# A change to a kernel

A Trainium2 kernel in Tile for eight cores. Each change is traced through the code before it is run; then its result is given, and at the end why.

## The inputs

From the reference program:

~~~python
D_MODEL = 2048
BATCH = 1
SEQ = 256
DEPTH = 1
D_MIX = D_MODEL
D_GMLP = D_MIX // 2
GMLP_GROUPS = 8
GMLP_GROUP_DIM = D_GMLP // GMLP_GROUPS
GMLP_CHUNK = 128
D_MLSTM = D_MIX - D_GMLP
MLSTM_HEADS = 4
MLSTM_HEAD_DIM = D_MLSTM // MLSTM_HEADS
MLSTM_CHUNK = 128
CONV_WIDTH = 4
PEER_HEADS = 8
PEER_N_KEYS = 128
PEER_N_EXPERTS = PEER_N_KEYS * PEER_N_KEYS
PEER_QUERY_DIM = 256
PEER_HALF_DIM = PEER_QUERY_DIM // 2
PEER_TOPK = 16
PEER_TOKEN_BLOCK = 128
N_MOD = 6
EPS = 1e-6
IN_COLS = 2 * D_GMLP + 4 * D_MLSTM + 2 * MLSTM_HEADS
IN_SPLITS = (D_GMLP, 2 * D_GMLP, 2 * D_GMLP + 2 * D_MLSTM,
             2 * D_GMLP + 3 * D_MLSTM, 2 * D_GMLP + 4 * D_MLSTM)
kernel_name = "hybrid_gmlp_mlstm_peer_block"
_drawn_inputs = setup_float32
def setup_float32(seed: int = 0) -> dict:
    key = jax.random.key(0)
    ks = jax.random.split(key, 24)
    nrm = jax.random.normal
    D, H, dh = D_MODEL, MLSTM_HEADS, MLSTM_HEAD_DIM
    b_gates = jnp.concatenate(
        [0.1 * nrm(ks[6], (DEPTH, H)),
         jnp.linspace(3.0, 6.0, H)[None, :] + 0.1 * nrm(ks[7], (DEPTH, H))], axis=-1)
    return {
        "x": nrm(ks[0], (BATCH, SEQ, D)),
        "c": nrm(ks[1], (BATCH, D)),
        "ada_w": nrm(ks[2], (DEPTH, D, N_MOD * D)) * (0.5 * D ** -0.5),
        "ada_b": 0.02 * nrm(ks[3], (DEPTH, N_MOD * D)),
        "norm_mix_g": 1.0 + 0.02 * nrm(ks[4], (DEPTH, D)),
        "w_in": nrm(ks[5], (DEPTH, D, IN_COLS)) * D ** -0.5,
        "b_gates": b_gates,
        "conv_w": nrm(ks[8], (DEPTH, CONV_WIDTH, 2 * D_MLSTM)) * CONV_WIDTH ** -0.5,
        "conv_b": 0.02 * nrm(ks[9], (DEPTH, 2 * D_MLSTM)),
        "gmlp_norm_g": 1.0 + 0.02 * nrm(ks[10], (DEPTH, GMLP_GROUPS, GMLP_GROUP_DIM)),
        "gmlp_w_spatial": nrm(ks[11], (DEPTH, GMLP_GROUPS, GMLP_CHUNK, GMLP_CHUNK)) * (0.5 * GMLP_CHUNK ** -0.5),
        "gmlp_b_spatial": 1.0 + 0.02 * nrm(ks[12], (DEPTH, GMLP_GROUPS, GMLP_CHUNK)),
        "mlstm_norm_g": 1.0 + 0.02 * nrm(ks[13], (DEPTH, H, dh)),
        "w_out": nrm(ks[14], (DEPTH, D_MIX, D)) * D_MIX ** -0.5,
        "norm_ffn_g": 1.0 + 0.02 * nrm(ks[15], (DEPTH, D)),
        "peer_w_query": nrm(ks[16], (DEPTH, D, PEER_HEADS * PEER_QUERY_DIM)) * D ** -0.5,
        "peer_sub_keys_1": nrm(ks[17], (DEPTH, PEER_N_KEYS, PEER_HALF_DIM)) * PEER_HALF_DIM ** -0.5,
        "peer_sub_keys_2": nrm(ks[18], (DEPTH, PEER_N_KEYS, PEER_HALF_DIM)) * PEER_HALF_DIM ** -0.5,
        "peer_expert_down": nrm(ks[19], (DEPTH, PEER_N_EXPERTS, D)) * D ** -0.5,
        "peer_expert_up": nrm(ks[20], (DEPTH, PEER_N_EXPERTS, D)) * PEER_HEADS ** -0.5,
        "final_norm_g": 1.0 + 0.02 * nrm(ks[21], (D,)),
    }
def setup_float32(seed=0):
    import zlib
    import numpy as np
    out = dict(_drawn_inputs(seed))
    spreads = {}
    factors = {'ada_b': 2.924,
     'norm_mix_g': 8.0,
     'conv_b': 200.0,
     'gmlp_norm_g': 64.0,
     'gmlp_b_spatial': 24.904,
     'mlstm_norm_g': 200.0,
     'norm_ffn_g': 50.392,
     'final_norm_g': 7.368,
     'conv_w': 8.0}
    for name, (base, spread) in spreads.items():
        noise = np.random.default_rng([zlib.crc32(name.encode()), seed]).standard_normal(out[name].shape)
        drawn = base * np.exp(spread * noise) if base else spread * noise
        out[name] = __import__('jax').numpy.asarray(drawn.astype(out[name].dtype))
    for name, factor in factors.items():
        out[name] = (out[name] * factor).astype(out[name].dtype)
    return out
def setup_inputs():
    return {k: jnp.asarray(v).astype(jnp.bfloat16) for k, v in setup_float32(0).items()}
~~~

## The kernel

This version passes the check below. Parts that the changes do not touch are left out, as marked.

~~~python
import concourse.bass as bass
from concourse import mybir
F32 = mybir.dt.float32
BF = mybir.dt.bfloat16
U32 = mybir.dt.uint32
A = mybir.AluOpType
AF = mybir.ActivationFunctionType
X = mybir.AxisListType.X
GROUPS = [list(range(8))]
EPS = 1e-6
def input_shard_spec():
    eight = ("core_a", "core_b", "hbm")
    return {
        "w_out": (None, None, eight),
        "peer_w_query": (None, None, eight),
        "peer_expert_down": (None, eight, None),
        "peer_expert_up": (None, eight, None),
        "gmlp_norm_g": (None, eight, None),
        "gmlp_w_spatial": (None, eight, None, None),
        "gmlp_b_spatial": (None, eight, None),
    }
def kernel(tc, ins, outs):
# ... lines 23 to 30 left out
    ET = mybir.EngineType
    order_cm = tc.manual_schedule(engines={ET.PE, ET.DVE, ET.Activation, ET.Pool})
    order_cm.__enter__()
    persist = tc.tile_pool(name="persist", bufs=1)
    P = persist.__enter__()
    stg_cm = tc.tile_pool(name="stg", bufs=4)
    STG = stg_cm.__enter__()
    ps_cm = tc.tile_pool(name="ps", bufs=6, space=bass.MemoryType.PSUM)
    PS = ps_cm.__enter__()
    tp_cm = tc.tile_pool(name="tp", bufs=2, space=bass.MemoryType.PSUM)
    TP = tp_cm.__enter__()
    def acc():
        return PS.tile([128, 512], F32, name="acc", tag="acc")
    def tpb():
        return TP.tile([128, 1024], BF, name="tpt", tag="tpt")
    mid_cm = tc.tile_pool(name="mid", bufs=1)
    M = mid_cm.__enter__()
    ph1_cm = tc.tile_pool(name="ph1", bufs=1)
    P1 = ph1_cm.__enter__()
    SYNC = mybir.DependencyInfo(mybir.DependencyClass.Sync, mybir.DependencyReason.DATA)
    chain = []
    def bulk(out, in_, depth=4):
        d = nc.sync.dma_start(out=out, in_=in_)
        if len(chain) >= depth:
            tc.add_manual_dep(d.ins, chain[-depth].ins.name, SYNC, reason="bounded loads in flight")
        chain.append(d)
        return d
    dma = nc.sync.dma_start
    gdma = nc.gpsimd.dma_start
    vec = M.tile([32, 128], BF, name="vec")
    vec2 = M.tile([34, 128], BF, name="vec2")
# ... lines 62 to 64 left out
    x_sb = P1.tile([128, 2, 2048], BF, name="x_sb", tag="xh")
# ... lines 66 to 69 left out
    for q in range(4):
        t = STG.tile([128, 4, 2, 256], BF, name="ada", tag="dn")
# ... lines 72 to 74 left out
    ones_f = P.tile([128, 128], F32, name="ones_f")
    nc.gpsimd.memset(ones_f[:], 1.0)
    id_f = P.tile([128, 128], F32, name="id_f")
    nc.gpsimd.affine_select(out=id_f[:], in_=ones_f[:], pattern=[[-1, 128]], compare_op=A.is_equal, fill=0.0,
                            base=0, channel_multiplier=1)
    id_b = P.tile([128, 128], BF, name="id_b")
    nc.vector.tensor_copy(id_b[:], id_f[:])
    nhalf = P.tile([128, 2], F32, name="nhalf")
    nc.vector.memset(nhalf[:], -0.5)
    ones_row = M.tile([1, 256], F32, name="ones_row")
    nc.vector.memset(ones_row[:], 1.0)
    neg_row = M.tile([1, 128], F32, name="neg_row")
# ... lines 87 to 90 left out
    WG8 = P1.tile([128, 16, 8], BF, name="WG8")
# ... lines 92 to 96 left out
    gdma(out=vec2[28:32, :],
         in_=ins["conv_b"][0].rearrange("(a n) -> a n", a=2)[:, ds(ghd * 256, 256)].rearrange("a (h q) -> a h q", q=128))
    gdma(out=vec2[32:34, :], in_=ins["norm_ffn_g"][0][ds(gpid * 256, 256)].rearrange("(h q) -> h q", q=128))
    bgt = M.tile([1, 2], BF, name="bgt")
    gdma(out=bgt[:, 0:1], in_=ins["b_gates"][0:1, ds(ghd, 1)])
    gdma(out=bgt[:, 1:2], in_=ins["b_gates"][0:1, ds(ghd + 4, 1)])
    WQ = P1.tile([128, 16, 256], BF, name="WQ")
    WK = P1.tile([128, 16, 256], BF, name="WK")
    WV = P1.tile([128, 16, 256], BF, name="WV")
    WU = P1.tile([128, 16, 128], BF, name="WU")
    WVG = P1.tile([128, 16, 128], BF, name="WVG")
    WO = P1.tile([128, 16, 128], BF, name="WO")
    def wload(W, off, n):
        for q in range(4):
            bulk(W[:, 4 * q:4 * q + 4, :], w_in[:, 4 * q:4 * q + 4, ds(off, n)])
    bulk(WG8[:], w_in[:, :, 6144:6152])
    wload(WQ, hd * 256 + 2048, 256)
    wload(WK, hd * 256 + 3072, 256)
# ... lines 115 to 118 left out
    ada2 = P.tile([128, 4, 16, 256], BF, name="ada2", tag="dT1")
    wout = P.tile([128, 16, 256], BF, name="wout", tag="wo")
    wqt = P.tile([128, 16, 258], BF, name="wq", tag="wq")
    wq = wqt[:].rearrange("p a b -> p (a b)")[:, 0:4096].rearrange("p (a b) -> p a b", a=16)
    for j in range(4):
        for q in range(4):
            bulk(ada2[:, j, 4 * q:4 * q + 4, :], ada_v[:, 4 * q:4 * q + 4, j + 2, ds(pid * 256, 256)])
        if j == 1:
            for q in range(4):
                bulk(wout[:, 4 * q:4 * q + 4, :],
                     ins["w_out"][0].rearrange("(k p) n -> p k n", p=128)[:, 4 * q:4 * q + 4, :])
    for q in range(4):
        bulk(wq[:, 4 * q:4 * q + 4, :], ins["peer_w_query"][0].rearrange("(k p) n -> p k n", p=128)[:, 4 * q:4 * q + 4, :])
    down_v = ins["peer_expert_down"][0].rearrange("(b p) d -> b p d", p=128)
    up_v = ins["peer_expert_up"][0].rearrange("(b p) d -> p b d", p=128)
    mall = M.tile([128, 8, 4], F32, name="mall")
    yall = P.tile([128, 2, 8, 256], BF, name="yall", tag="ya")
    sfall = P.tile([128, 8, 2], F32, name="sfall")
    xse = P.tile([128, 16, 130], F32, name="xse", tag="xa")
# ... lines 138 to 140 left out
    sq_junk = M.tile([128, 256], BF, name="sq_junk")
    xr = P1.tile([128, 16, 256], F32, name="xr", tag="xr")
    xj = xr[:].rearrange("p a b -> p (a b)").bitcast(BF)
    ssx = M.tile([128, 3], F32, name="ssx")
    nc.scalar.activation(xj[:, 0:2048], x_sb[:, 0, :], AF.Square, accum_out=ssx[:, 0:1])
    nc.vector.scalar_tensor_tensor(xj[:, 2048:3200], x_sb[:, 1, 0:1152], 1.0, x_sb[:, 1, 0:1152], A.mult, A.mult,
                                   accum_out=ssx[:, 1:2])
    nc.scalar.activation(xj[:, 3200:4096], x_sb[:, 1, 1152:2048], AF.Square, accum_out=ssx[:, 2:3])
    nc.vector.tensor_add(ssx[:, 1:2], ssx[:, 1:2], ssx[:, 2:3])
    rx = M.tile([128, 2], F32, name="rx")
    def rsqrt_mean(dst, src, n):
        nc.vector.tensor_scalar(dst, src, 1.0 / n, EPS, A.mult, A.add)
        nc.gpsimd.tensor_tensor(dst, dst, nhalf[:, 0:dst.shape[1]], A.pow)
    def bcast_cols(cols, name, pool):
        p = acc()
        for i in range(2):
            d = pool.tile([128, 128], F32, name=name + "d%d" % i, tag="bd%d" % i)
            nc.vector.tensor_scalar_mul(d[:], ones_f[:], cols[:, i:i + 1])
            nc.tensor.matmul(p[:, i * 128:(i + 1) * 128], lhsT=d[:], rhs=id_f[:], start=True, stop=True)
        r = pool.tile([128, 256], F32, name=name)
        nc.vector.tensor_copy(r[:], p[:, 0:256])
        return r
    rsqrt_mean(rx[:], ssx[:, 0:2], 2048.0)
    tv = tpb()
    nc.tensor.transpose(tv[:, 0:32], vec[:], id_b[0:32, 0:32])
    vT = M.tile([128, 32], F32, name="vT")
    nc.vector.tensor_copy(vT[:], tv[:, 0:32])
    cth = M.tile([128, 16], F32, name="cth")
    nc.scalar.activation(cth[:], vT[:, 0:16], AF.Tanh, scale=0.5)
    csil = M.tile([128, 16], F32, name="csil")
    nc.vector.tensor_scalar(csil[:], cth[:], 0.5, 0.5, A.mult, A.add)
    nc.vector.tensor_mul(csil[:], csil[:], vT[:, 0:16])
    chl = M.tile([128, 16, 2], BF, name="chl")
    nc.vector.tensor_copy(chl[:, :, 0], csil[:])
    nc.vector.tensor_sub(chl[:, :, 1], csil[:], chl[:, :, 0])
    wsp = M.tile([128, 128], BF, name="wsp")
    gdma(out=wsp[:], in_=ins["gmlp_w_spatial"][0, 0])
    x_own = M.tile([128, 2, 256], BF, name="x_own")
    gdma(out=x_own[:], in_=ins["x"][0].rearrange("(i p) d -> p i d", p=128)[:, :, ds(gpid * 256, 256)])
    keys = M.tile([128, 2, 128], BF, name="keys")
    gdma(out=keys[:, 0, :], in_=ins["peer_sub_keys_1"][0])
    gdma(out=keys[:, 1, :], in_=ins["peer_sub_keys_2"][0])
    def xgroup(g):
        t = tpb()
        for kk in range(4):
            k = 4 * g + kk
            for i in range(2):
                nc.tensor.transpose(t[:, kk * 256 + i * 128:kk * 256 + (i + 1) * 128],
                                    x_sb[:, i, k * 128:(k + 1) * 128], id_b[:])
        return t
    def xscale(g, t):
        nc.vector.tensor_tensor(xr[:, 4 * g:4 * g + 4, :], t[:].rearrange("p (a b) -> p a b", a=4),
                                rxb[:, None, :].to_broadcast([128, 4, 256]), A.mult)
# ... lines 194 to 198 left out
    for k in range(16):
        for m in range(4):
            nc.tensor.matmul(mp1[:, 2 * m:2 * m + 2], lhsT=ada1[k // 4][:, k % 4, m // 2, (m % 2) * 128:(m % 2 + 1) * 128],
                             rhs=chl[:, k, :], start=(k == 0 and m == 0), stop=(k == 15), skip_group_check=True)
    t2_ = xgroup(2)
    xscale(1, t1_)
    tv2 = tpb()
    nc.tensor.transpose(tv2[:, 0:34], vec2[:], id_b[0:34, 0:34])
    wT = M.tile([128, 34], F32, name="wT")
    nc.vector.tensor_copy(wT[:], tv2[:, 0:34])
    mod1 = M.tile([128, 4], F32, name="mod1")
# ... lines 210 to 216 left out
    gg_bc = M.tile([128, 128], BF, name="gg_bc")
    gdma(out=gg_bc[:], in_=ins["gmlp_norm_g"][0, 0:1, :].partition_broadcast(128))
    gb_bc = M.tile([128, 128], BF, name="gb_bc")
    gdma(out=gb_bc[:], in_=ins["gmlp_b_spatial"][0, 0:1, :].partition_broadcast(128))
    mg_bc = M.tile([128, 128], BF, name="mg_bc")
    mg_flat = ins["mlstm_norm_g"].rearrange("a h d -> a (h d)")
    gdma(out=mg_bc[:], in_=mg_flat[:, ds(gpid * 128, 128)].partition_broadcast(128))
    fg_bc = P.tile([128, 256], BF, name="fg_bc")
    gdma(out=fg_bc[:], in_=ins["final_norm_g"].rearrange("(a n) -> a n", a=1)[:, ds(gpid * 256, 256)].partition_broadcast(128))
    maskadd = M.tile([128, 256], F32, name="maskadd")
    nc.gpsimd.memset(maskadd[:], 0.0)
    nc.gpsimd.affine_select(out=maskadd[:], in_=maskadd[:], pattern=[[1, 256]], compare_op=A.is_ge, fill=-1e30,
                            base=0, channel_multiplier=-1)
    nc.gpsimd.affine_select(out=wsp[:], in_=wsp[:], pattern=[[-1, 128]], compare_op=A.is_ge, fill=0.0, base=0,
                            channel_multiplier=1)
    iota_b = M.tile([128, 128], BF, name="iota_b")
    nc.gpsimd.iota(iota_b[:], pattern=[[1, 128]], base=0, channel_multiplier=0, allow_small_or_imprecise_dtypes=True)
    iota16 = P.tile([128, 16], F32, name="iota16")
    nc.gpsimd.iota(iota16[:], pattern=[[1, 16]], base=0, channel_multiplier=0, allow_small_or_imprecise_dtypes=True)
    loc16 = P.tile([128, 16], BF, name="loc16")
    gdma(out=loc16[:], in_=iota_b[:, ds(gpid * 16, 16)])
    txo = tpb()
    for j in range(2):
        for i in range(2):
            nc.tensor.transpose(txo[:, j * 256 + i * 128:j * 256 + (i + 1) * 128], x_own[:, i, j * 128:(j + 1) * 128],
                                id_b[:])
    xoT = P.tile([128, 2, 256], F32, name="xoT")
    nc.scalar.copy(xoT[:].rearrange("p a b -> p (a b)"), txo[:, 0:512])
    tk = tpb()
    for j in range(2):
        nc.tensor.transpose(tk[:, j * 128:(j + 1) * 128], keys[:, j, :], id_b[:])
    keysT = P.tile([128, 2, 128], BF, name="keysT")
    nc.scalar.copy(keysT[:].rearrange("p a b -> p (a b)"), tk[:, 0:256])
    am = M.tile([128, 8, 2], F32, name="am")
    nc.vector.tensor_scalar_add(am[:], mall[:, :, 2:4], 1.0)
    nc.vector.tensor_mul(am[:], am[:], vT[:, 16:32].rearrange("p (a b) -> p a b", b=2))
    h = P1.tile([128, 16, 256], BF, name="h", tag="xh")
    for k in range(16):
        c, j = k // 2, k % 2
        if k % 5 in (0, 2, 4):
            nc.vector.tensor_scalar(h[:, k, :], xr[:, k, :], am[:, c, j:j + 1], mall[:, c, j:j + 1], A.mult, A.add)
        else:
            nc.scalar.activation(h[:, k, :], xr[:, k, :], AF.Identity, bias=mall[:, c, j:j + 1],
                                 scale=am[:, c, j:j + 1])
    def projT(dst, W, col):
        for k in range(16):
            nc.tensor.matmul(dst, lhsT=W[:, k, col], rhs=h[:, k, :], start=(k == 0), stop=(k == 15))
    def projN(dst, W, i):
        for k in range(16):
            nc.tensor.matmul(dst, lhsT=h[:, k, i * 128:(i + 1) * 128], rhs=W[:, k, :], start=(k == 0), stop=(k == 15))
    post = P1.tile([128, 4096], F32, name="post", tag="xr")
    used = [0]
    def carve(n, rows=128):
        r = post[0:rows, used[0]:used[0] + n]
        used[0] += n
        return r
    pQ = acc()
    projT(pQ[:, 0:256], WQ, slice(0, 128))
    pG = acc()
    for i in range(2):
        for k in range(16):
            nc.tensor.matmul(pG[:, i * 8:(i + 1) * 8], lhsT=h[:, k, i * 128:(i + 1) * 128], rhs=WG8[:, k, :],
                             start=(k == 0), stop=(k == 15))
    g4 = M.tile([128, 4], F32, name="g4")
    nc.vector.tensor_copy(g4[:].rearrange("p (a b) -> p a b", b=1),
                          pG[:, 0:16].rearrange("p (a b) -> p a b", b=4)[:, :, ds(vhd, 1)])
    projT(pQ[:, 256:512], WQ, slice(128, 256))
    pR = acc()
    for i in range(2):
        for z in range(2):
            nc.tensor.matmul(pR[0:1, z * 256 + i * 128:z * 256 + (i + 1) * 128], lhsT=g4[:, 2 * i + z:2 * i + z + 1],
                             rhs=id_f[:], start=True, stop=True)
    pK = acc()
    projT(pK[:, 0:256], WK, slice(0, 128))
    projT(pK[:, 256:512], WK, slice(128, 256))
    pV = acc()
    projN(pV[:, 0:256], WV, 0)
    projN(pV[:, 256:512], WV, 1)
    bgf = M.tile([1, 2], F32, name="bgf")
# ... lines 296 to 303 left out
    qk = M.tile([128, 4, 256], BF, name="qk")
    cva = [carve(256) for _ in range(4)]
    thb = [carve(256) for _ in range(2)]
    def qsrc(m):
        return (pQ if m < 2 else pK)[:, (m % 2) * 256:(m % 2) * 256 + 256]
    def conv_id(m):
        nc.scalar.activation(cva[m], qsrc(m), AF.Identity, bias=wT[:, 28 + m:29 + m], scale=wT[:, 24 + m:25 + m])
    def conv_tap(m):
        for sft in range(1, 4):
            w = wT[:, 12 + 4 * (3 - sft) + m:13 + 4 * (3 - sft) + m]
            nc.vector.scalar_tensor_tensor(cva[m][:, sft:], qsrc(m)[:, 0:256 - sft], w, cva[m][:, sft:], A.mult, A.add)
# ... lines 315 to 325 left out
    vm = M.tile([128, 2, 257], BF, name="vm")
# ... lines 327 to 341 left out
    rcol = M.tile([128, 4], F32, name="rcol")
    nc.vector.tensor_copy(rcol[:], pM[:, 256:260])
    emn = M.tile([128, 2], F32, name="emn")
    nc.scalar.activation(emn[:], rcol[:, 2:4], AF.Exp)
    Wt = M.tile([128, 384], F32, name="Wt")
# ... lines 347 to 362 left out
    vg = M.tile([128, 2, 128], F32, name="vg")
    so = M.tile([128, 2, 128], F32, name="so")
    ssv = M.tile([128, 2], F32, name="ssv")
# ... lines 366 to 369 left out
    Pt = M.tile([128, 3, 128], BF, name="Pt")
# ... lines 371 to 373 left out
    uT = M.tile([128, 256], F32, name="uT")
    nc.scalar.activation(uT[:], pU[:, 0:256], AF.Gelu)
    rsqrt_mean(ssv[:], ssv[:], 128.0)
    vn = M.tile([128, 2, 128], BF, name="vn")
# ... lines 378 to 381 left out
    wspT = M.tile([128, 128], BF, name="wspT")
# ... lines 383 to 391 left out
    def mod2_matmul(j):
        for k in range(16):
            for hh in range(2):
                m = 2 * j + hh
                nc.tensor.matmul(mp2[:, 2 * m:2 * m + 2], lhsT=ada2[:, j, k, hh * 128:(hh + 1) * 128],
                                 rhs=chl[:, k, :], start=(j == 0 and k == 0 and hh == 0), stop=(k == 15),
                                 skip_group_check=True)
    mod2_matmul(0)
    mod2_matmul(1)
    ssn = M.tile([128, 2], F32, name="ssn")
    den = M.tile([128, 2], F32, name="den")
    fac = M.tile([128, 2], F32, name="fac")
    for i in range(2):
        s1 = slice(i, i + 1)
        nc.scalar.activation(den[:, s1], pA[i][:, 256:257], AF.Abs)
        nc.scalar.activation(sq_junk[:, 0:256], pA[i][:, 0:256], AF.Square, accum_out=ssn[:, s1])
    nc.vector.tensor_tensor(den[:], den[:], emn[:], A.max)
    nc.vector.scalar_tensor_tensor(den[:], den[:], EPS, den[:], A.mult, A.mult)
    nc.vector.scalar_tensor_tensor(fac[:], ssn[:], 1.0 / 256.0, den[:], A.mult, A.add)
    nc.gpsimd.tensor_tensor(fac[:], fac[:], nhalf[:], A.pow)
    yT = [P.tile([128, 256], BF, name="yT%d" % z) for z in range(2)]
    ygt = M.tile([128, 2, 128], F32, name="ygt")
    nc.vector.tensor_tensor(ygt[:], pm[:, 0:256].rearrange("p (a b) -> p a b", a=2),
                            gb_bc[:, None, :].to_broadcast([128, 2, 128]), A.add)
    nc.vector.tensor_mul(yT[0][:], ygt[:].rearrange("p a b -> p (a b)"), uT[:])
    cc.remote_dma_broadcast_einops(yall[:, 0], yT[0][:], remote_sem=cc.sems[1], repeat="R p f -> S p R f")
    nc.vector.tensor_scalar_mul(fac[:], fac[:], 0.5)
    ym = M.tile([128, 2, 128], BF, name="ym")
    ty = tpb()
    for i in range(2):
        s1 = slice(i, i + 1)
        nc.vector.scalar_tensor_tensor(ym[:, i, :], pA[i][:, ds(vhalf * 128, 128)], fac[:, s1], so[:, i, :], A.mult, A.mult)
        nc.tensor.transpose(ty[:, i * 128:(i + 1) * 128], ym[:, i, :], id_b[:])
    y1_ready = nc.vector.tensor_copy(yT[1][:], ty[:, 0:256])
    cc.remote_dma_broadcast_einops(yall[:, 1], yT[1][:], remote_sem=cc.sems[2], repeat="R p f -> S p R f")
    for z in range(2):
        cc.wait_inc(cc.sems[1 + z], 16, acquire=[yall[:, z]])
    mod2_matmul(2)
    px = [acc(), acc()]
    def outproj(z):
        for jj in range(2):
            for kk in range(8):
                nc.tensor.matmul(px[jj][:, 0:256], lhsT=wout[:, z * 8 + kk, jj * 128:(jj + 1) * 128],
                                 rhs=yall[:, z, kk, :], start=(z == 0 and kk == 0), stop=(z == 1 and kk == 7))
    outproj(0)
    mod2_matmul(3)
    mod2 = P.tile([128, 8], F32, name="mod2")
    nc.vector.tensor_reduce(mod2[:], mp2[:, 0:16].rearrange("p (m z) -> p m z", z=2), X, A.add)
    nc.vector.tensor_add(mod2[:], mod2[:], wT[:, 4:12])
    af2 = P.tile([128, 2], F32, name="af2")
# ... lines 442 to 446 left out
    for cm in (ph1_cm, mid_cm):
        cm.__exit__(None, None, None)
    ph2_cm = tc.tile_pool(name="ph2", bufs=1, reuse_waits="tile")
    P2 = ph2_cm.__enter__()
    x2 = xoT
    x2sq = P2.tile([128, 2, 256], BF, name="x2sq", tag="sq")
    ones_c = P2.tile([128, 1], BF, name="ones_c")
    nc.vector.memset(ones_c[:], 1.0)
    msg = P2.tile([128, 2, 129], F32, name="msg", tag="pl")
    pss = acc()
    for j in range(2):
        nc.vector.scalar_tensor_tensor(x2[:, j, :], px[j][:, 0:256], mod2[:, j:j + 1], xoT[:, j, :],
                                       A.mult, A.add)
        nc.scalar.activation(x2sq[:, j, :], x2[:, j, :], AF.Square)
    nc.scalar.activation(msg[:, 0, 0:128].bitcast(BF), x2[:, 0, :], AF.Identity, scale=af2[:, 0:1])
    nc.vector.tensor_scalar_mul(msg[:, 1, 0:128].bitcast(BF), x2[:, 1, :], af2[:, 1:2])
    for i in range(2):
        for j in range(2):
            nc.tensor.matmul(pss[:, i:i + 1], lhsT=x2sq[:, j, i * 128:(i + 1) * 128], rhs=ones_c[:],
                             start=(j == 0), stop=(j == 1))
    x_ready = nc.vector.tensor_copy(msg[:, :, 128], pss[:, 0:2])
    cc.remote_dma_broadcast_einops(xse[:, :, 1:130], msg[:], remote_sem=cc.sems[4],
                                   repeat="R p j f -> S p (R j) f")
    cc.wait_inc(cc.sems[4], 16, acquire=[xse[:, :, 1:130]])
    cc_cm.__exit__(None, None, None)
    xb = xse[:].bitcast(BF)
    sfv = sfall[:].rearrange("p a b -> p (a b)")
    nc.vector.tensor_copy(xb[:, :, 0], sfv)
    nc.vector.tensor_sub(xb[:, :, 1], sfv, xb[:, :, 0])
    downT = [P.tile([128, 16, 1024], BF, name="downT%d" % z, tag="dT%d" % z) for z in range(2)]
    up = P2.tile([128, 16, 2048], BF, name="up")
    dns = {}
    def load(b):
        dns[b] = STG.tile([128, 2048], BF, name="dn", tag="dn")
        for z in range(2):
            d = bulk(dns[b][:, z * 1024:(z + 1) * 1024], down_v[b][:, z * 1024:(z + 1) * 1024], 3)
            if (b, z) == (0, 0):
                tc.add_manual_dep(d.ins, y1_ready.ins.name, SYNC, reason="behind the exchange")
            if (b, z) == (4, 0):
                tc.add_manual_dep(d.ins, x_ready.ins.name, SYNC, reason="behind the exchange")
    def load_up(q):
        bulk(up[:, q, :], up_v[:, q, :], 3)
    def tr(b, engs):
        dn = dns[b]
        for hh in range(2):
            t = tpb()
            for kk in range(8):
                k = hh * 8 + kk
                nc.tensor.transpose(t[:, kk * 128:(kk + 1) * 128], dn[:, k * 128:(k + 1) * 128], id_b[:])
            dstv = downT[b // 8][:, hh * 8:(hh + 1) * 8, (b % 8) * 128:(b % 8 + 1) * 128]
            srcv = t[:].rearrange("p (a b) -> p a b", a=8)
            if engs[hh] == "v":
                nc.vector.tensor_copy(dstv, srcv)
            else:
                nc.scalar.copy(dstv, srcv)
        if 3 < b:
            load_up(b - 4)
        if b + 4 < 16:
            load(b + 4)
        if b == 15:
            for q in range(12, 16):
                load_up(q)
    gel = P.tile([128, 16, 256], BF, name="gel", tag="ya")
    pre = P2.tile([128, 2, 256], F32, name="pre")
    bE = P2.tile([128, 16], F32, name="bE")
    pes = {}
    def fp(b):
        pe_ = acc()
        for k in range(16):
            nc.tensor.matmul(pe_[:, 0:258], lhsT=downT[b // 8][:, k, (b % 8) * 128:(b % 8 + 1) * 128], rhs=xb[:, k, 0:258],
                             start=(k == 0), stop=(k == 15))
        pes[b] = pe_
    def fe(b):
        pe_ = pes[b]
        nc.vector.tensor_reduce(bE[:, b:b + 1], pe_[:, 0:2], X, A.add)
        nc.vector.tensor_tensor(pre[:, b % 2, :], pe_[:, 2:258], rfb[:], A.mult)
        nc.scalar.activation(gel[:, b, :], pre[:, b % 2, :], AF.Gelu, bias=bE[:, b:b + 1])
    for b in range(4):
        load(b)
    px2 = acc()
    for i in range(2):
        for j in range(2):
            nc.tensor.transpose(px2[:, i * 256 + j * 128:i * 256 + (j + 1) * 128], x2[:, j, i * 128:(i + 1) * 128],
                                id_f[:])
    x2t = P2.tile([128, 2, 256], F32, name="x2t")
    nc.scalar.copy(x2t[:].rearrange("p a b -> p (a b)"), px2[:])
    gfb = bcast_cols(mod2[:, 6:8], "gfb", P2)
    for b in range(4):
        tr(b, "va")
    rf = P2.tile([128, 2], F32, name="rf")
    nc.vector.tensor_reduce(rf[:], xse[:, :, 129].rearrange("p (r j) -> p j r", j=2), X, A.add)
    rsqrt_mean(rf[:], rf[:], 2048.0)
    pq = [acc(), acc()]
    qT = P2.tile([128, 2, 256], BF, name="qT")
    sqc = P2.tile([128, 2], F32, name="sqc")
    sqb = P2.tile([128, 2, 128], BF, name="sqb")
    for j in range(2):
        for k in range(16):
            nc.tensor.matmul(pq[j][:, 0:258], lhsT=wq[:, k, j * 128:(j + 1) * 128], rhs=xb[:, k, 0:258],
                             start=(k == 0), stop=(k == 15))
        nc.vector.tensor_copy(qT[:, j, :], pq[j][:, 2:258])
        nc.vector.tensor_reduce(sqc[:, j:j + 1], pq[j][:, 0:2], X, A.add)
        nc.vector.tensor_scalar_mul(sqb[:, j, :], ones_f[:], sqc[:, j:j + 1])
    tr(4, "aa")
    pk = acc()
    for j in range(2):
        nc.tensor.matmul(pk[:, j * 128:(j + 1) * 128], lhsT=sqb[:, j, :], rhs=keysT[:, j, :], start=True, stop=True)
    sqk = P2.tile([128, 256], F32, name="sqk", tag="sq")
    nc.scalar.copy(sqk[:], pk[:, 0:256])
    Ss = []
    for i in range(2):
        ps_ = acc()
        for j in range(2):
            nc.tensor.matmul(ps_[:, j * 128:(j + 1) * 128], lhsT=qT[:, j, i * 128:(i + 1) * 128], rhs=keysT[:, j, :],
                             start=True, stop=True)
        S = P2.tile([128, 2, 128], F32, name="S", tag="S%d" % i)
        nc.vector.scalar_tensor_tensor(S[:].rearrange("p a b -> p (a b)"), ps_[:, 0:256], rf[:, i:i + 1], sqk[:],
                                       A.mult, A.add)
        Ss.append(S)
    rfb = bcast_cols(rf, "rfb", P2)
    pick = P2.tile([128, 2, 48], F32, name="pick")
    rc = P.tile([128, 2, 2, 8, 128], BF, name="rc", tag="wo")
    fa = P.tile([128, 2, 8, 129], F32, name="fa", tag="wq")
    pall = P2.tile([128, 3, 256], BF, name="pall", tag="pl")
    cc_cm = tc.collective(replica_groups=GROUPS, sems=7,
                          shared_outs=[pall[:], rc[:, 0, 0], rc[:, 0, 1], rc[:, 1, 0], rc[:, 1, 1], fa[:, 0], fa[:, 1]])
    cc = cc_cm.__enter__()
    def topk(i):
        S = Ss[i]
        v = P2.tile([128, 2, 16], F32, name="v%d" % i)
        ix = P2.tile([128, 2, 16], U32, name="ix%d" % i)
# ... lines 578 to 588 left out
        ixf = P2.tile([128, 2, 16], F32, name="ixf%d" % i)
        nc.gpsimd.tensor_copy(ixf[:], ix[:])
        cand = P2.tile([128, 16, 16], F32, name="cand%d" % i)
        nc.vector.tensor_tensor(cand[:], v[:, 0, :, None].to_broadcast([128, 16, 16]),
                                v[:, 1, None, :].to_broadcast([128, 16, 16]), A.add)
        yield
        cf = cand[:].rearrange("p a b -> p (a b)")
        tv_ = P2.tile([128, 16], F32, name="tv%d" % i)
        tpos = P2.tile([128, 16], U32, name="tpos%d" % i)
# ... lines 598 to 607 left out
        ngm = P2.tile([128, 1], F32, name="ngm%d" % i)
        nc.vector.tensor_scalar_mul(ngm[:], tv_[:, 0:1], -0.5)
        yield
        ex = P2.tile([128, 16], F32, name="ex%d" % i)
        nc.scalar.activation(ex[:], tv_[:], AF.Tanh, bias=ngm[:], scale=0.5)
        ab = P2.tile([128, 2, 16], U32, name="ab%d" % i)
# ... lines 614 to 617 left out
        abf = P2.tile([128, 2, 16], F32, name="abf%d" % i)
        nc.vector.tensor_copy(abf[:], ab[:])
        yield
        eq = P2.tile([128, 2, 16, 16], BF, name="eq%d" % i)
        nc.vector.tensor_tensor(eq[:], abf[:, :, :, None].to_broadcast([128, 2, 16, 16]),
                                iota16[:, None, None, :].to_broadcast([128, 2, 16, 16]), A.is_equal)
        yield
        nc.vector.tensor_tensor(eq[:], eq[:], ixf[:, :, None, :].to_broadcast([128, 2, 16, 16]), A.mult)
        yield
        nc.vector.tensor_reduce(pick[:, i, 0:32].rearrange("p (a b) -> p a b", a=2), eq[:], X, A.add)
        yield
        exd = P2.tile([128, 16], F32, name="exd%d" % i)
        nc.vector.tensor_scalar(exd[:], ex[:], -1.0, 1.0, A.mult, A.add)
        yield
        nc.vector.reciprocal(exd[:], exd[:])
        yield
        gs = P2.tile([128, 1], F32, name="gs%d" % i)
        nc.vector.scalar_tensor_tensor(ex[:], ex[:], 1.0, exd[:], A.add, A.mult, accum_out=gs[:])
        yield
        nc.vector.reciprocal(gs[:], gs[:])
# ... lines 638 to 640 left out
    tops = [topk(0), topk(1)]
    def pump(n):
        for _ in range(n):
            for g in tops:
                next(g, None)
    for b in range(3):
        fp(b)
        tr(b + 5, "aa")
        pump(6)
    for b in range(3, 6):
        fe(b - 3)
        fp(b)
        pump(100 if b == 5 else 6)
        tr(b + 5, "aa")
    pp = [acc(), acc()]
    pmsg = P2.tile([16, 3, 256], BF, name="pmsg")
    for z in range(3):
        for i in range(2):
            dst = pp[0][0:16, z * 256 + i * 128:z * 256 + (i + 1) * 128] if z < 2 else pp[1][0:16, i * 128:(i + 1) * 128]
            nc.tensor.transpose(dst, pick[:, i, z * 16:(z + 1) * 16], id_f[:])
    nc.vector.tensor_copy(pmsg[:, 0:2, :].rearrange("p a b -> p (a b)"), pp[0][0:16, :])
    nc.vector.tensor_copy(pmsg[:, 2, :], pp[1][0:16, 0:256])
    cc.remote_dma_broadcast_einops(pall[:].rearrange("p a b -> p (a b)"), pmsg[:].rearrange("p a b -> p (a b)"),
                                   remote_sem=cc.sems[0], repeat="R p f -> S (R p) f")
    cc.wait_inc(cc.sems[0], 16, acquire=[pall[:]])
    fe(3)
    fe(4)
    fp(6)
    fe(5)
    tr(11, "aa")
    fp(7)
    fe(6)
    tr(12, "aa")
    fe(7)
    oh1s = {}
    o2s = {}
    def first_onehot(i):
        tsl = slice(i * 128, (i + 1) * 128)
        if i == 0:
            oh1s[i] = P2.tile([128, 16, 128], BF, name="oh10")
        else:
            oh1s[i] = P.tile([128, 16, 128], BF, name="oh11", tag="xa")
        oh1 = oh1s[i]
        for e in range(16):
            nc.vector.tensor_scalar(oh1[:, e, :], pall[:, 0, tsl], loc16[:, e:e + 1], None, A.is_equal)
        nc.vector.tensor_tensor(oh1[:], oh1[:], pall[:, 2, None, tsl].to_broadcast([128, 16, 128]), A.mult)
    def second_onehot(i, e0, e1):
        if i not in o2s:
            o2s[i] = P.tile([128, 128, 128], BF, name="oh2%d" % i, tag="dT%d" % i)
        for e in range(e0, e1):
            eng = nc.gpsimd if e % 6 == 5 else nc.vector
            eng.tensor_scalar(o2s[i][:, e, :], pall[:, 1, i * 128:(i + 1) * 128], float(e), None, A.is_equal)
    act = gel
    pgs = {}
    def gates(i, ch):
        pg = acc()
        for tt in range(32):
            t = ch * 32 + tt
            nc.tensor.matmul(pg[:, tt * 16:(tt + 1) * 16], lhsT=o2s[i][:, :, t], rhs=oh1s[i][:, :, t], start=True,
                             stop=True)
        pgs[i, ch] = pg
    def mask(i, ch, b0, b1):
        t0 = i * 128 + ch * 32
        nc.vector.tensor_tensor(act[:, b0:b1, t0:t0 + 32],
                                pgs[i, ch][:].rearrange("p (t i) -> p i t", i=16)[:, b0:b1, :],
                                gel[:, b0:b1, t0:t0 + 32], A.mult)
    first_onehot(0)
    cuts = [0, 32, 64, 96, 128]
    for b in range(8, 12):
        fp(b)
        second_onehot(0, cuts[b - 8], cuts[b - 7])
        fe(b)
        if b < 11:
            tr(b + 5, "aa")
    for ch in range(4):
        fp(12 + ch)
        gates(0, ch)
        fe(12 + ch)
        mask(0, ch, 0, 12)
    for ch in range(4):
        mask(0, ch, 12, 16)
    fmsg = [P2.tile([128, 129], F32, name="fmsg%d" % i) for i in range(2)]
    ybs, pys = {}, {}
    def second(i, n):
        if i not in ybs:
            ybs[i] = STG.tile([128, 2, 8, 128], BF, name="ybi", tag="dn")
        py = acc()
        for b in range(16):
            nc.tensor.matmul(py[:].rearrange("p (c q) -> p c q", c=8), lhsT=act[:, b, i * 128:(i + 1) * 128],
                             rhs=up[:, b, :].rearrange("p (c n q) -> p n c q", c=8, n=4)[:, n], start=(b == 0),
                             stop=(b == 15))
        dst = ybs[i][:, n // 2, :, (n % 2) * 64:(n % 2 + 1) * 64]
        if n % 2 == 0 or i == 0:
            nc.scalar.copy(dst, py[:].rearrange("p (c q) -> p c q", c=8))
        else:
            nc.vector.tensor_copy(dst, py[:].rearrange("p (c q) -> p c q", c=8))
    def send_y(i, hf):
        cc.remote_dma_broadcast_einops(rc[:, i, hf], ybs[i][:, hf], remote_sem=cc.sems[1 + 2 * i + hf],
                                       rearrange="R p S f -> S p R f")
        cc.wait_inc(cc.sems[1 + 2 * i + hf], 16, acquire=[rc[:, i, hf]])
    x3s = [P2.tile([128, 256], F32, name="x3%d" % i, tag="S%d" % i) for i in range(2)]
    fss = [P2.tile([128, 2], F32, name="fss%d" % i) for i in range(2)]
    def sum_y(i, hf):
        pr = acc()
        sl = slice(hf * 128, (hf + 1) * 128)
        for r in range(8):
            nc.tensor.matmul(pr[:, 0:128], lhsT=id_b[:], rhs=rc[:, i, hf, r, :], start=(r == 0), stop=(r == 7))
        x3 = x3s[i]
        nc.vector.tensor_tensor(x3[:, sl], pr[:, 0:128], gfb[:, sl], A.mult)
        nc.vector.tensor_add(x3[:, sl], x3[:, sl], x2t[:, i, sl])
        x3j = P2.tile([128, 256], F32, name="x3j", tag="pl")
        nc.scalar.activation(x3j[:, sl], x3[:, sl], AF.Square, accum_out=fss[i][:, hf:hf + 1])
        nc.vector.tensor_mul(fmsg[i][:, hf * 64:(hf + 1) * 64].bitcast(BF), x3[:, sl], fg_bc[:, sl])
    def send_x(i):
        nc.vector.tensor_add(fmsg[i][:, 128:129], fss[i][:, 0:1], fss[i][:, 1:2])
        cc.remote_dma_broadcast_einops(fa[:, i], fmsg[i][:], remote_sem=cc.sems[5 + i], repeat="R p f -> S p R f")
        cc.wait_inc(cc.sems[5 + i], 16, acquire=[fa[:, i]])
    def last(i):
        ro = P2.tile([128, 1], F32, name="ro%d" % i)
        nc.vector.tensor_reduce(ro[:], fa[:, i, :, 128], X, A.add)
        rsqrt_mean(ro[:], ro[:], 2048.0)
        ob = STG.tile([128, 8, 256], BF, name="ob", tag="dn")
        nc.vector.tensor_scalar_mul(ob[:], fa[:, i, :, 0:128].bitcast(BF), ro[:])
        dma(out=out[0].rearrange("(i p) d -> i p d", p=128)[i], in_=ob[:].rearrange("p a b -> p (a b)"))
    first_onehot(1)
    second_onehot(1, 0, 40)
    second(0, 0)
    second_onehot(1, 40, 80)
    second(0, 1)
    send_y(0, 0)
    second_onehot(1, 80, 128)
    second(0, 2)
    gates(1, 0)
    gates(1, 1)
    second(0, 3)
    mask(1, 0, 0, 16)
    mask(1, 1, 0, 16)
    send_y(0, 1)
    gates(1, 2)
    gates(1, 3)
    mask(1, 2, 0, 16)
    mask(1, 3, 0, 16)
    second(1, 0)
    sum_y(0, 0)
    sum_y(0, 1)
    send_x(0)
    second(1, 1)
    send_y(1, 0)
    second(1, 2)
    last(0)
    second(1, 3)
    send_y(1, 1)
    sum_y(1, 0)
    sum_y(1, 1)
    send_x(1)
    last(1)
    cc_cm.__exit__(None, None, None)
    for cm in (ph2_cm, tp_cm, ps_cm, stg_cm, persist):
        cm.__exit__(None, None, None)
    order_cm.__exit__(None, None, None)
~~~

## The check

Each version is built for the chip and then run in the instruction-level simulator with its race detector on. The run must end, and the outputs must be finite and agree with the reference within bounds. A version can fail by a data race, a semaphore race, a deadlock, NaN or inf, wrong values, a read of memory that it has not written, or a refusal by the build. The simulator fills memory that was never written with NaN and refuses most reads of bytes that still belong to an earlier tile. Tile gives a tile its slot at its first write; tiles of one tag take their slots in the order in which the code first writes them, while other ready work may be reordered; a deadlock over slots is found when the kernel is built.

## Change 1, to the kernel above

~~~diff
--- before.py
+++ after.py
@@ -127,10 +127,16 @@
             for q in range(4):
                 bulk(wout[:, 4 * q:4 * q + 4, :],
                      ins["w_out"][0].rearrange("(k p) n -> p k n", p=128)[:, 4 * q:4 * q + 4, :])
-    for q in range(4):
-        bulk(wq[:, 4 * q:4 * q + 4, :], ins["peer_w_query"][0].rearrange("(k p) n -> p k n", p=128)[:, 4 * q:4 * q + 4, :])
+    def load_wq(q):
+        return bulk(wq[:, 4 * q:4 * q + 4, :],
+                    ins["peer_w_query"][0].rearrange("(k p) n -> p k n", p=128)[:, 4 * q:4 * q + 4, :])
+    load_wq(0)
     down_v = ins["peer_expert_down"][0].rearrange("(b p) d -> b p d", p=128)
     up_v = ins["peer_expert_up"][0].rearrange("(b p) d -> p b d", p=128)
+    def warm(n):
+        w = acc()
+        for _ in range(n):
+            nc.tensor.matmul(w[:, 0:256], lhsT=id_b[:], rhs=ones_f[:].bitcast(BF), start=True, stop=True)
     mall = M.tile([128, 8, 4], F32, name="mall")
     yall = P.tile([128, 2, 8, 256], BF, name="yall", tag="ya")
     sfall = P.tile([128, 8, 2], F32, name="sfall")
@@ -229,7 +235,7 @@
                             base=0, channel_multiplier=-1)
     nc.gpsimd.affine_select(out=wsp[:], in_=wsp[:], pattern=[[-1, 128]], compare_op=A.is_ge, fill=0.0, base=0,
                             channel_multiplier=1)
-    iota_b = M.tile([128, 128], BF, name="iota_b")
+    iota_b = P.tile([128, 128], BF, name="iota_b")
     nc.gpsimd.iota(iota_b[:], pattern=[[1, 128]], base=0, channel_multiplier=0, allow_small_or_imprecise_dtypes=True)
     iota16 = P.tile([128, 16], F32, name="iota16")
     nc.gpsimd.iota(iota16[:], pattern=[[1, 16]], base=0, channel_multiplier=0, allow_small_or_imprecise_dtypes=True)
@@ -258,6 +264,7 @@
         else:
             nc.scalar.activation(h[:, k, :], xr[:, k, :], AF.Identity, bias=mall[:, c, j:j + 1],
                                  scale=am[:, c, j:j + 1])
+    warm(14)
     def projT(dst, W, col):
         for k in range(16):
             nc.tensor.matmul(dst, lhsT=W[:, k, col], rhs=h[:, k, :], start=(k == 0), stop=(k == 15))
@@ -426,8 +433,23 @@
     cc.remote_dma_broadcast_einops(yall[:, 1], yT[1][:], remote_sem=cc.sems[2], repeat="R p f -> S p R f")
     for z in range(2):
         cc.wait_inc(cc.sems[1 + z], 16, acquire=[yall[:, z]])
+    downT = [P.tile([128, 16, 1024], BF, name="downT%d" % z, tag="dT%d" % z) for z in range(2)]
+    dns = {}
+    def load(b):
+        dns[b] = STG.tile([128, 2048], BF, name="dn", tag="dn")
+        for z in range(2):
+            d = bulk(dns[b][:, z * 1024:(z + 1) * 1024], down_v[b][:, z * 1024:(z + 1) * 1024], 3)
+            if (b, z) == (1, 0):
+                tc.add_manual_dep(d.ins, x_ready.ins.name, SYNC, reason="behind the exchange")
+    def load_up(q):
+        bulk(up[:, q, :], up_v[:, q, :], 3)
+    for q in range(1, 4):
+        d = load_wq(q)
+        tc.add_manual_dep(d.ins, y1_ready.ins.name, SYNC, reason="behind the exchange")
+    load(0)
     mod2_matmul(2)
     px = [acc(), acc()]
+    warm(12)
     def outproj(z):
         for jj in range(2):
             for kk in range(8):
@@ -473,19 +495,9 @@
     sfv = sfall[:].rearrange("p a b -> p (a b)")
     nc.vector.tensor_copy(xb[:, :, 0], sfv)
     nc.vector.tensor_sub(xb[:, :, 1], sfv, xb[:, :, 0])
-    downT = [P.tile([128, 16, 1024], BF, name="downT%d" % z, tag="dT%d" % z) for z in range(2)]
     up = P2.tile([128, 16, 2048], BF, name="up")
-    dns = {}
-    def load(b):
-        dns[b] = STG.tile([128, 2048], BF, name="dn", tag="dn")
-        for z in range(2):
-            d = bulk(dns[b][:, z * 1024:(z + 1) * 1024], down_v[b][:, z * 1024:(z + 1) * 1024], 3)
-            if (b, z) == (0, 0):
-                tc.add_manual_dep(d.ins, y1_ready.ins.name, SYNC, reason="behind the exchange")
-            if (b, z) == (4, 0):
-                tc.add_manual_dep(d.ins, x_ready.ins.name, SYNC, reason="behind the exchange")
-    def load_up(q):
-        bulk(up[:, q, :], up_v[:, q, :], 3)
+    for b in range(1, 4):
+        load(b)
     def tr(b, engs):
         dn = dns[b]
         for hh in range(2):
@@ -521,8 +533,6 @@
         nc.vector.tensor_reduce(bE[:, b:b + 1], pe_[:, 0:2], X, A.add)
         nc.vector.tensor_tensor(pre[:, b % 2, :], pe_[:, 2:258], rfb[:], A.mult)
         nc.scalar.activation(gel[:, b, :], pre[:, b % 2, :], AF.Gelu, bias=bE[:, b:b + 1])
-    for b in range(4):
-        load(b)
     px2 = acc()
     for i in range(2):
         for j in range(2):
@@ -531,8 +541,7 @@
     x2t = P2.tile([128, 2, 256], F32, name="x2t")
     nc.scalar.copy(x2t[:].rearrange("p a b -> p (a b)"), px2[:])
     gfb = bcast_cols(mod2[:, 6:8], "gfb", P2)
-    for b in range(4):
-        tr(b, "va")
+    tr(0, "va")
     rf = P2.tile([128, 2], F32, name="rf")
     nc.vector.tensor_reduce(rf[:], xse[:, :, 129].rearrange("p (r j) -> p j r", j=2), X, A.add)
     rsqrt_mean(rf[:], rf[:], 2048.0)
@@ -544,10 +553,12 @@
         for k in range(16):
             nc.tensor.matmul(pq[j][:, 0:258], lhsT=wq[:, k, j * 128:(j + 1) * 128], rhs=xb[:, k, 0:258],
                              start=(k == 0), stop=(k == 15))
+        if j == 0:
+            rfb = bcast_cols(rf, "rfb", P2)
         nc.vector.tensor_copy(qT[:, j, :], pq[j][:, 2:258])
         nc.vector.tensor_reduce(sqc[:, j:j + 1], pq[j][:, 0:2], X, A.add)
         nc.vector.tensor_scalar_mul(sqb[:, j, :], ones_f[:], sqc[:, j:j + 1])
-    tr(4, "aa")
+    tr(1, "aa")
     pk = acc()
     for j in range(2):
         nc.tensor.matmul(pk[:, j * 128:(j + 1) * 128], lhsT=sqb[:, j, :], rhs=keysT[:, j, :], start=True, stop=True)
@@ -563,7 +574,6 @@
         nc.vector.scalar_tensor_tensor(S[:].rearrange("p a b -> p (a b)"), ps_[:, 0:256], rf[:, i:i + 1], sqk[:],
                                        A.mult, A.add)
         Ss.append(S)
-    rfb = bcast_cols(rf, "rfb", P2)
     pick = P2.tile([128, 2, 48], F32, name="pick")
     rc = P.tile([128, 2, 2, 8, 128], BF, name="rc", tag="wo")
     fa = P.tile([128, 2, 8, 129], F32, name="fa", tag="wq")
@@ -643,17 +653,15 @@
         for _ in range(n):
             for g in tops:
                 next(g, None)
-    for b in range(3):
+    tr(2, "aa")
+    for b in range(5):
         fp(b)
-        tr(b + 5, "aa")
-        pump(6)
-    for b in range(3, 6):
-        fe(b - 3)
-        fp(b)
-        pump(100 if b == 5 else 6)
-        tr(b + 5, "aa")
+        pump((8, 6, 4, 4, 100)[b])
+        if b:
+            fe(b - 1)
+        tr(b + 3, "aa")
     pp = [acc(), acc()]
-    pmsg = P2.tile([16, 3, 256], BF, name="pmsg")
+    pmsg = P2.tile([16, 3, 256], BF, name="pmsg", tag="sq")
     for z in range(3):
         for i in range(2):
             dst = pp[0][0:16, z * 256 + i * 128:z * 256 + (i + 1) * 128] if z < 2 else pp[1][0:16, i * 128:(i + 1) * 128]
@@ -663,40 +671,34 @@
     cc.remote_dma_broadcast_einops(pall[:].rearrange("p a b -> p (a b)"), pmsg[:].rearrange("p a b -> p (a b)"),
                                    remote_sem=cc.sems[0], repeat="R p f -> S (R p) f")
     cc.wait_inc(cc.sems[0], 16, acquire=[pall[:]])
-    fe(3)
     fe(4)
-    fp(6)
-    fe(5)
-    tr(11, "aa")
-    fp(7)
-    fe(6)
-    tr(12, "aa")
-    fe(7)
+    for b in range(5, 8):
+        fp(b)
+        fe(b)
+        tr(b + 3, "aa")
     oh1s = {}
     o2s = {}
-    def first_onehot(i):
+    def first_onehot(i, eng):
         tsl = slice(i * 128, (i + 1) * 128)
-        if i == 0:
-            oh1s[i] = P2.tile([128, 16, 128], BF, name="oh10")
-        else:
-            oh1s[i] = P.tile([128, 16, 128], BF, name="oh11", tag="xa")
-        oh1 = oh1s[i]
+        oh1s[i] = P2.tile([128, 16, 128], BF, name="oh10") if i == 0 else STG.tile([128, 16, 128], BF, name="oh11", tag="dn")
         for e in range(16):
-            nc.vector.tensor_scalar(oh1[:, e, :], pall[:, 0, tsl], loc16[:, e:e + 1], None, A.is_equal)
-        nc.vector.tensor_tensor(oh1[:], oh1[:], pall[:, 2, None, tsl].to_broadcast([128, 16, 128]), A.mult)
-    def second_onehot(i, e0, e1):
+            eng.tensor_scalar(oh1s[i][:, e, :], pall[:, 0, tsl], loc16[:, e:e + 1], None, A.is_equal)
+    def first_gate(i):
+        tsl = slice(i * 128, (i + 1) * 128)
+        nc.vector.tensor_tensor(oh1s[i][:], oh1s[i][:], pall[:, 2, None, tsl].to_broadcast([128, 16, 128]), A.mult)
+    def second_onehot(i, t0, t1):
         if i not in o2s:
             o2s[i] = P.tile([128, 128, 128], BF, name="oh2%d" % i, tag="dT%d" % i)
-        for e in range(e0, e1):
-            eng = nc.gpsimd if e % 6 == 5 else nc.vector
-            eng.tensor_scalar(o2s[i][:, e, :], pall[:, 1, i * 128:(i + 1) * 128], float(e), None, A.is_equal)
+        for t in range(t0, t1):
+            eng = nc.gpsimd if t % 5 == 4 else nc.vector
+            eng.tensor_scalar(o2s[i][:, t, :], iota_b[:], pallf[:, i * 128 + t:i * 128 + t + 1], None, A.is_equal)
     act = gel
     pgs = {}
     def gates(i, ch):
         pg = acc()
         for tt in range(32):
             t = ch * 32 + tt
-            nc.tensor.matmul(pg[:, tt * 16:(tt + 1) * 16], lhsT=o2s[i][:, :, t], rhs=oh1s[i][:, :, t], start=True,
+            nc.tensor.matmul(pg[:, tt * 16:(tt + 1) * 16], lhsT=o2s[i][:, t, :], rhs=oh1s[i][:, :, t], start=True,
                              stop=True)
         pgs[i, ch] = pg
     def mask(i, ch, b0, b1):
@@ -704,31 +706,51 @@
         nc.vector.tensor_tensor(act[:, b0:b1, t0:t0 + 32],
                                 pgs[i, ch][:].rearrange("p (t i) -> p i t", i=16)[:, b0:b1, :],
                                 gel[:, b0:b1, t0:t0 + 32], A.mult)
-    first_onehot(0)
-    cuts = [0, 32, 64, 96, 128]
-    for b in range(8, 12):
+    pallf = P2.tile([128, 256], F32, name="pallf")
+    nc.vector.tensor_copy(pallf[:], pall[:, 1, :])
+    first_onehot(0, nc.vector)
+    first_gate(0)
+    for b in range(8, 13):
         fp(b)
-        second_onehot(0, cuts[b - 8], cuts[b - 7])
-        fe(b)
-        if b < 11:
-            tr(b + 5, "aa")
-    for ch in range(4):
-        fp(12 + ch)
-        gates(0, ch)
-        fe(12 + ch)
-        mask(0, ch, 0, 12)
+        if b > 8:
+            fe(b - 1)
+        second_onehot(0, (b - 8) * 20, (b - 7) * 20)
+        tr(b + 3, "aa")
+    fp(13)
+    fe(12)
+    second_onehot(0, 100, 116)
+    gates(0, 0)
+    fp(14)
+    fe(13)
+    mask(0, 0, 0, 12)
+    second_onehot(0, 116, 128)
+    first_onehot(1, nc.gpsimd)
+    gates(0, 1)
+    fp(15)
+    fe(14)
+    mask(0, 1, 0, 12)
+    gates(0, 2)
+    fe(15)
+    gates(0, 3)
+    mask(0, 2, 0, 12)
+    mask(0, 3, 0, 12)
     for ch in range(4):
         mask(0, ch, 12, 16)
+    first_gate(1)
     fmsg = [P2.tile([128, 129], F32, name="fmsg%d" % i) for i in range(2)]
     ybs, pys = {}, {}
-    def second(i, n):
+    def second(i, n, b0=0, b1=16):
         if i not in ybs:
             ybs[i] = STG.tile([128, 2, 8, 128], BF, name="ybi", tag="dn")
-        py = acc()
-        for b in range(16):
+        if b0 == 0:
+            pys[i, n] = acc()
+        py = pys[i, n]
+        for b in range(b0, b1):
             nc.tensor.matmul(py[:].rearrange("p (c q) -> p c q", c=8), lhsT=act[:, b, i * 128:(i + 1) * 128],
                              rhs=up[:, b, :].rearrange("p (c n q) -> p n c q", c=8, n=4)[:, n], start=(b == 0),
                              stop=(b == 15))
+        if b1 < 16:
+            return
         dst = ybs[i][:, n // 2, :, (n % 2) * 64:(n % 2 + 1) * 64]
         if n % 2 == 0 or i == 0:
             nc.scalar.copy(dst, py[:].rearrange("p (c q) -> p c q", c=8))
@@ -762,24 +784,26 @@
         ob = STG.tile([128, 8, 256], BF, name="ob", tag="dn")
         nc.vector.tensor_scalar_mul(ob[:], fa[:, i, :, 0:128].bitcast(BF), ro[:])
         dma(out=out[0].rearrange("(i p) d -> i p d", p=128)[i], in_=ob[:].rearrange("p a b -> p (a b)"))
-    first_onehot(1)
-    second_onehot(1, 0, 40)
+    second_onehot(1, 0, 32)
     second(0, 0)
-    second_onehot(1, 40, 80)
-    second(0, 1)
+    second_onehot(1, 32, 64)
+    second(0, 1, 0, 8)
+    gates(1, 0)
+    mask(1, 0, 0, 16)
+    second(0, 1, 8, 16)
+    second_onehot(1, 64, 96)
     send_y(0, 0)
-    second_onehot(1, 80, 128)
     second(0, 2)
-    gates(1, 0)
     gates(1, 1)
-    second(0, 3)
-    mask(1, 0, 0, 16)
     mask(1, 1, 0, 16)
+    second_onehot(1, 96, 128)
+    second(0, 3, 0, 6)
+    gates(1, 2)
+    mask(1, 2, 0, 16)
+    second(0, 3, 6, 16)
+    gates(1, 3)
+    mask(1, 3, 0, 16)
     send_y(0, 1)
-    gates(1, 2)
-    gates(1, 3)
-    mask(1, 2, 0, 16)
-    mask(1, 3, 0, 16)
     second(1, 0)
     sum_y(0, 0)
     sum_y(0, 1)
~~~

### Trace

1. Hunks in order.
- `load_wq` splits the `wq` load; only `load_wq(0)` stays early. `warm(n)` takes an `acc` bank.
- `iota_b` moves from pool M to P.
- `warm(14)` comes before the projections.
- `downT`, `dns`, `load` and `load_up` are defined after the yall waits; `load_wq(1..3)` wait on `y1_ready`, then `load(0)`; `warm(12)` precedes outproj.
- `load(1..3)` follow `up`; the x_ready edge moves to (1,0).
- `rfb` is made inside the `pq` loop, and the `tr` calls are spread.
- The fp/fe/tr/pump order changes; `pmsg` takes tag "sq".
- `oh11` moves from tag "xa" to STG "dn"; `first_gate` is split off.
- `o2s` is laid out [p, t, e], filled from `iota_b` and the new `pallf`.
- `second` may be split in two; gates and masks are interleaved.

2. Names. Does `load` use `x_ready` or `up` too early? `load(0)` tests `(b, z) == (1, 0)`, which is false for z=0 and 1, so `x_ready` is not evaluated. `load(1)` runs after `x_ready = ...`. `load_up` is first called by tr(4), after `up = P2.tile`. `y1_ready` is assigned above the wq loop.

3. Could the load edges form a cycle? load_wq(1) waits for `y1_ready`, a copy of `ty`, which needs no part of wq. load(1) waits for `x_ready`, which needs wout, ada2 and the yall exchange; all their loads precede it in `chain`. load(0) z=0 has depth 3, so `chain[-3]` is load_wq(1). Every edge points backwards.

4. warm. `id_b` is [128,128] BF and `ones_f[:].bitcast(BF)` is [128,256] BF; output is 256 fp32 columns, 1 KiB of one bank. Both operands were written before. Each matmul is start and stop, and nobody reads `w`. At warm(12), `mp2` is still an open accumulation, but `w` is a separate live tile and thus a separate bank, so its clearing of written-bits cannot reach mp2. `px` is first written after `w`, in the code's order.

5. downT order. tr(0), tr(1), tr(2) precede the loop; trips b=0, 2, 4 run fp(0)/tr(3), fp(2)/tr(5), fp(4)/tr(7). Then fp(5)/tr(8) through fp(7)/tr(10), fp(8)/tr(11) through fp(12)/tr(15), and fp(13..15). Each fp(b) follows tr(b). tr(8) is the first write of downT[1], whose tag was ada2's; ada2's last read is mod2_matmul(3), long before. up rows 0..11 load at tr(4..15), and 12..15 at tr(15), so all sixteen come before `second`.

6. dn slots, four. ada fills four; dns[0] takes the first one's slot after the mp1 matmuls. tr(b) then loads b+4, up to 15. oh11 is first written after tr(15), in the slot of dns[12], whose reads ended in tr(12). ybi0, ybi1 and ob0 follow; ob1 needs oh11's slot, last read by gates(1,3), which is well before last(1). No circular wait arises.

7. PSUM live counts, six slots. At gates(0,0): pg0 and pe13, pe12 draining. At fp(15): pg0, pg1, pe14, pe15. At gates(0,2): pg0, pg1, pg2 and pe15, with pe14 draining: five at most. fe(15) follows, then pg3. Later py and one pg coexist. Split `second(0,1,0,8)` keeps its own bank; start is only at b=0 and stop only at b=15, and gates(1,0) uses another bank, so the pending sum keeps its bits.

8. rfb. bd0 and bd1 were used by gfb, whose matmuls precede. On PE the order is pq[0], then the rfb matmuls, then pq[1]; on DVE the diagonals and the r copy precede the qT copy. `rf` is written by rsqrt_mean before. fe(0) first reads rfb in trip b=1. Ordered.

9. fe and topk. fe(0..3) run in trips 1..4, fe(4) afterwards, fe(5..7) in their own loop, fe(8..11) one trip late, then fe(12..15) singly: each once. `pre[:, b % 2]` alternates. pump(100) in trip 4 finishes both generators before `pick` is transposed. topk is partly left out.

10. One-hot layout. `pall` has partition (rank, slot), free (z, token). Old lhsT at token t was o2[:, e, t] = (pall[:,1,t] == e). New lhsT `o2s[i][:, t, :]` holds (iota_b[e] == pallf[:, i*128+t]). For t=0, 64 and 127 of i=1 the columns are 128, 192, 255 of 256. Values below 128 are exact in bf16. Writes cover t in [0,20)..[80,100), [100,116), [116,128) for i=0, and four 32s for i=1. gates(0,0) reads t 0..31, gates(1,0) too: both written before.

11. Moved readers. iota_b is read in phase two; P outlives M. oh11 takes pall before first_gate(1); x3j takes tag "pl" in sum_y, after it. second_onehot(1) reads pallf, its own tile. mask(0,0,0,12) comes after fe(13), so gel rows 0..11 exist; rows 12..15 wait for fe(15). mask(1,ch) writes tokens 128 up, while second(0,n) reads below 128.

12. Legality on Pool: `first_onehot(1, nc.gpsimd)` has a bf16 pointer scalar, `loc16`. The Trainium skill grants a pointer scalar its own dtype for the Vector engine and does not say it for GpSimd. All operands are SBUF, so the PSUM ban is untouched. This stays a risk.

13. Space in phase two. pmsg frees 1536, the sq slot grows 1024 to 1536, pallf adds 1024: net 0. iota_b adds 256 to P. Bare printed bytes: P was 104080, STG 16384, P2 91906, in all 212370; now 212626. The Trainium skill puts usable space at about 208 KiB, 212992 if exact, leaving 366. Rounding each small tile to 32 bytes makes the old sum 212768 and the new one 213024, which is 32 over. The limit is given only as approximate and some lines are left out, so neither a fit nor a refusal is proven.

14. Remaining reuse: pmsg in tag sq follows sqk, whose last reader is the second S instruction, before pmsg's first write. rc and fa still follow wout's and wq's last reads.

15. Weighing. Orders, slots, layouts and written ranges all close. Two refusals stay possible: space by a few bytes, and the bf16 scalar on Pool. The riskiest new access is the `lhsT=o2s[i][:, t, :]` read, closed by the `second_onehot` ranges that precede each gates. The forecast is a pass, with a build refusal over space as the main alternative.

Verdict before the run: it passes the check (chance of passing: 63 in 100).

### Result

The version was refused by the build.

~~~text
ValueError: Not enough space for pool "ph2" with 90.09375 kb per partition, max_allocated=0 in MemoryType.SB. There was 89.90625 kb per partition left
Pool allocated at kernel.py:546
~~~

## Trying a fix

Step 13 weighed this fault: ph2 asks 90.09375 kb, 192 bytes above the 89.90625 left, since iota_b's 256 bytes in P exceed the 64 spare before. pallf's own 1024 bytes can go: slot S1 is idle between topk(1) and x3s[1], which is written after every second_onehot.

~~~diff
--- before.py
+++ after.py
@@ -707,5 +707,5 @@
                                 pgs[i, ch][:].rearrange("p (t i) -> p i t", i=16)[:, b0:b1, :],
                                 gel[:, b0:b1, t0:t0 + 32], A.mult)
-    pallf = P2.tile([128, 256], F32, name="pallf")
+    pallf = P2.tile([128, 256], F32, name="pallf", tag="S1")
     nc.vector.tensor_copy(pallf[:], pall[:, 1, :])
     first_onehot(0, nc.vector)
~~~

ph2 shrinks by 1024 bytes to 89.09375 kb, 832 bytes below what is left. S1 now passes from S to pallf to x3s[1]: pump(100) finishes topk(1) before pallf is written, and sum_y(1, 0) comes after second_onehot(1, 96, 128), so no circular wait arises. The refusal came before ph2's instructions were built, so the bf16 scalar loc16 on Pool and the interleaving remain untested risks. Chance of passing: 80 in 100.

The patched version passed the check.

The run confirms that the space now suffices; the patched version was not run on a chip. The patch cures the fault and gives up no part of the change; the tag "S0" would serve equally. One forecast reading is false: "The refusal came before ph2's instructions were built". The size in the message already counts ph2's tiles, declared throughout phase two. That `pump(100)` exhausts topk(1) rests partly on left-out lines.

## Why change 1 failed

The rule comes from the message: a pool must fit in the bytes still free per partition. Before the change `iota_b` lay in pool M, which is exited before ph2 opens, so it took nothing from phase two. Inside ph2 the tag "sq" for `pmsg` saves what `pallf` spends, so the request stayed the same and only the room shrank.

On a chip. The build refuses this version, so no program exists and nothing reaches a chip.

The trace in hindsight. Step 13 had the fault and let it go. Its rounded sum for the new version, 213024, stood 32 bytes above 208 KiB, yet it closed with "neither a fit nor a refusal is proven" and step 15 forecast a pass.

It took the left-out lines as doubt in both directions, but further tiles can only add bytes. Its own numbers put the old version 224 bytes under the limit and the change at 256 more.

Its parts were good. P and STG round to 120768 bytes, leaving 92256 for ph2, exactly the message's figure. If the limit is 212992, the message implies 120928 bytes held before ph2, 160 more than the printed tiles give. The limit is approximate on the skill page, so that split is likely, not proven.

Step 12's other risk, the bf16 scalar `loc16` on Pool, remains in the patched version. Build and simulator accept it; on a chip it is not run.

To carry over. When a change moves a tile into a pool that stays open, or adds one to a nearly full pool, add up the slots of the live pools, each as large as the largest tile of its tag, rounded to 32 bytes and counted `bufs` times. If the printed tiles alone exceed the roughly 208 KiB that the Trainium skill's page "SBUF — State Buffer" gives, forecast a refusal.
